# A change to a kernel

A Trainium2 kernel in raw Bass. Each change is traced through the code before it is run; then its result is given, and at the end why.

## The inputs

From the reference program:

~~~python
D_MODEL = 1024
BATCH = 1
SEQ = 256
DEPTH = 2
HEAD_DIM = 64
HEADS_PER_GROUP = 8
DILATION_GROUPS = ((128, 1), (512, 4), (2048, 16))
N_GROUPS = len(DILATION_GROUPS)
ATTN_WIDTH = N_GROUPS * HEADS_PER_GROUP * HEAD_DIM
ATTN_OUT_WIDTH = HEADS_PER_GROUP * HEAD_DIM
CONV_CH = D_MODEL
CONV_WIDTH = 31
D_FF = ((8 * D_MODEL // 3 + 255) // 256) * 256
IN_WIDTH = 3 * ATTN_WIDTH + 2 * CONV_CH + 2 * D_MODEL
ROPE_THETA = 10000.0
Q_BLOCK = 128
EPS = 1e-6
NEG = -1e30
MIX_WIDTH = D_MODEL
FOURIER_WIDTH = MIX_WIDTH // 2
N_HEADS = (MIX_WIDTH - FOURIER_WIDTH) // HEAD_DIM
N_KV_HEADS = 2
KV_GROUP = N_HEADS // N_KV_HEADS
WINDOW = 128
BLOCK = 128
D_FF_2 = 2816
CONV_WIDTH_2 = 3
Q_COLS = N_HEADS * HEAD_DIM
KV_COLS = N_KV_HEADS * HEAD_DIM
IN_COLS = FOURIER_WIDTH + Q_COLS + 2 * KV_COLS
_drawn_inputs = setup_inputs
def setup_inputs(seed=0):
    out = dict(first_inputs(seed))
    for name, value in second_inputs(seed + 1).items():
        if name != "x":
            out[name + "_2"] = value
    return out
def setup_inputs(seed=0):
    import zlib
    import numpy as np
    out = dict(_drawn_inputs(seed))
    spreads = {}
    factors = {'ffn1_norm': 3.976,
     'mix_norm': 4.738,
     'q_norm': 8.0,
     'k_norm': 8.0,
     'conv_ln_g': 3.813,
     'conv_ln_b': 3.227,
     'ffn2_norm': 4.735,
     'norm1_2': 3.7,
     'b_fourier_2': 3.787,
     'q_norm_2': 8.0,
     'k_norm_2': 8.0,
     'sink_2': 8.0,
     'g_fourier_out_2': 6.17,
     'g_attn_out_2': 5.374,
     'norm2_2': 5.554,
     'conv_b_2': 5.508}
    for name, (base, spread) in spreads.items():
        noise = np.random.default_rng([zlib.crc32(name.encode()), seed]).standard_normal(out[name].shape)
        drawn = base * np.exp(spread * noise) if base else spread * noise
        out[name] = __import__('jax').numpy.asarray(drawn.astype(out[name].dtype))
    for name, factor in factors.items():
        out[name] = (out[name] * factor).astype(out[name].dtype)
    return out
~~~

## The kernel

This version passes the check below. Parts that the changes do not touch are left out, as marked.

~~~python
import math
import numpy as np
import concourse.bass as bass
from concourse import mybir
F32 = mybir.dt.float32
F32R = mybir.dt.float32r
ALU = mybir.AluOpType
ACT = mybir.ActivationFunctionType
AX = mybir.AxisListType
P = 128
D = 1024
S = 256
KT = D // P
L = 2
DFF = 2816
JT = DFF // P
# ... lines 17 to 20 left out
TAPS = 31
HALF = TAPS // 2
EPS = 1e-6
NEG = -1e30
TAPS_GLU, TAPS_QK, TAPS_V, TAPS_HEAD = 7, 6, 8, 16
SLOTS = 3
# ... lines 27 to 40 left out
FFN2_0 = WOUT0 + 8
# ... lines 42 to 52 left out
P1 = {}
P2 = {}
def _columns(table, spec):
    at = 0
    for name, n in spec:
        table[name] = at
        at += n
    return at
NP1 = _columns(P1, [("ffn1", 8), ("mix", 8), ("ffn2", 8), ("final", 8), ("glu_b", 16), ("qk_b", 24),
                    ("gate_b", 16), ("qk_g", 6), ("conv_w", 8 * TAPS), ("conv_b", 8), ("ln_g", 8),
                    ("ln_b", 8), ("proj_b", 8)])
NP2 = _columns(P2, [("norm1", 8), ("q_g", 1), ("k_g", 1), ("sink", 8), ("four_b", 4), ("four_g", 4),
# ... lines 65 to 71 stand in the diff
GATE_BANKS = (2, 7)
# ... lines 73 to 85 left out
ADDED = tuple(range(QK0, QK0 + 12)) + tuple(range(GATE0, GATE0 + 6))
ADDED_IN = tuple(sum(c % SLOTS == s for c in ADDED) for s in range(SLOTS))
# ... lines 88 to 91 left out
class Count:
# ... lines 93 to 96 left out
    def at(self, name, ahead=0):
        v = self.n.get(name, 0) + ahead
        for reg, per in self.loops:
            if per.get(name, 0):
                v = reg * per[name] + v
        return v
    def up(self, name, k=1):
        self.n[name] = self.n.get(name, 0) + k
        self.followed.add(name)
        return self.at(name)
    def enter(self, reg, per):
        self.loops.append((reg, per))
        before = dict(self.n), self.followed
# ... lines 110 to 112 left out
        before = dict(self.n), self.followed
# ... lines 114 to 118 left out
    def leave(self, before, times):
        _, per = self.loops.pop()
        before, outer = before
# ... lines 122 to 127 left out
_FFN_LOOP = dict(hi=3, lo=3, pe=3, slot=3, load0=16, load1=16, load2=16, half=1, up=2, silu=2, prod=2,
                 hidhi=2, hid=2)
PER_FFN1 = dict(_FFN_LOOP)
# ... lines 131 to 134 left out
def _ffns(n):
    return dict(half=n * (PAIRS - 1), up=n * JT, silu=n * JT, prod=n * JT, hidhi=n * JT, hid=n * JT,
# ... lines 137 to 147 stand in the diff
    o=4, yc=4, asq=4, asum=1, astat=1, astd=1, uhi=2, uh=2, dft=1, ghi=4, g=4, seq=1, fhi=2, f=2, yf=2, fsum=1, fstat=1,
    fstd=1, mf=4, mixhi=4, mixh=4, wo=1, tap0=JT, conv3=JT, link=1 + 2 * 2 + 3 + 1 + 8 + 1 + 2 + 1 + 2 + 1 + 1 + JT)
class Semaphores:
    NAMES = ("const", "prmld", "gains", "xld0", "xld1", "xld2", "xld3", "load0a", "hi0a", "lo0a", "bv", "mask1", "mask2",
             "spread2", "hi", "lo", "pe", "x", "sq", "stat", "std", "h32", "hhi", "h", "prm", "silu", "prod", "hidhi", "hid",
             "half", "sig", "u", "z", "zg", "turn0", "turn1", "turn2", "zsq", "qstat", "qvar", "qstd", "qrstd", "qbc", "bg", "rot",
# ... lines 154 to 160 stand in the diff
    state = {"at": -(-nc.sbuf_base // 64) * 64}
    def sb(name, shape, dt, at=None):
        size = int(np.prod(shape[1:])) * 4
        if at is None:
            at = state["at"]
            state["at"] += -(-size // 64) * 64
        return nc.alloc_sbuf_tensor_at(name, shape, dt, offset=at)
# ... lines 168 to 172 left out
    h_lo = sb("h_lo", [P, KT, S], F32R)
# ... lines 174 to 179 stand in the diff
    prm_all = sb("prm_all", [P, L * (NP1 + NP2)], F32)
    prm = sb("prm", [P, max(NP1, NP2)], F32)
    qk_bg = sb("qk_bg", [P, 4 * QK_CHUNKS], F32)
    gate_hb = sb("gate_hb", [P, 16], F32)
    std = sb("std", [P, 2, S], F32)
    rstd = sb("rstd", [P, 2, S], F32)
    small = sb("small", [P, 96], F32)
    at_a = state["at"]
# ... lines 188 to 190 left out
    at_v = state["at"]
    v_sb = sb("v", [P, 2, GROUPS * 512], F32)
    hid_hi = sb("hid_hi", [P, 2, S], F32R, at_v)
    hid_lo = sb("hid_lo", [P, 2, S], F32R, at_v + 2048)
    silu_t = sb("silu_t", [P, 2, S], F32, at_v + 4096)
# ... lines 196 to 201 stand in the diff
    n_lo = sb("n_lo", [P, KT, S], F32R, at_u + KT * S * 4)
# ... lines 203 to 217 left out
    last_hi = sb("last_hi", [P, 2, S], F32R, at_t)
    last_lo = sb("last_lo", [P, 2, S], F32R, at_t + 2048)
    end_hi = sb("end_hi", [P, 2, S], F32R, at_t + 4096)
    end_lo = sb("end_lo", [P, 2, S], F32R, at_t + 6144)
# ... lines 222 to 228 left out
    epsv = sb("epsv", [P, S], F32, at_a + 14336)
    pt2 = sb("pt2", [P, 2, 4, P], F32, at_a + 16384)
    ya = sb("ya", [P, 4, S], F32, at_a + 20480)
# ... lines 232 to 237 stand in the diff
    c3 = sb("c3", [P, 2, 2, S], F32, at_a + 6144)
    g_hi = sb("g_hi", [P, 2, 2, 512], F32R, at_u)
    g_lo = sb("g_lo", [P, 2, 2, 512], F32R, at_u + 8192)
    yf = sb("yf", [P, 4, S], F32, at_u + 16384)
# ... lines 242 to 244 left out
    psum = nc.alloc_psum_tensor("bank", [P, 8, 512], F32)
    bank = [psum[:, i, :] for i in range(8)]
    ident = const[:, C["ident"]:C["ident"] + P]
# ... lines 248 to 254 stand in the diff
        return t.rearrange("p (j s) -> p j s", j=2)
    def natural(t):
        return t.rearrange("p (i e) -> p e i", e=2)
    def evens_first(t):
        return t.rearrange("p (e i) -> p e i", e=2)
    def sp_program(sp):
        cnt = Count({})
        def chunk(c, src, half):
            sp.wait_ge(sem["lo"], cnt.up("lo"))
            w = CW // 2 if half else CW
            sp.dma_start(raw[:, c % SLOTS, 0:w], src[:, 0:w]).then_inc(load[c % SLOTS], 16)
# ... lines 266 to 322 left out
    def pe_program(pe):
        cnt = Count(dict(lo=SLOTS))
        first = {}
        mm = nc.tensor.matmul
        def mm3(out, w_hi, w_lo, a_hi, a_lo, start=False):
# ... lines 328 to 330 left out
        def take(name, k=1):
            pe.wait_ge(sem[name], cnt.up(name, k))
        def tile(part, c, i, n=P):
            return part[:, c % SLOTS, i * P:i * P + n]
        def gates_and_values(t):
# ... lines 336 to 338 left out
            for k in range(KT):
# ... lines 340 to 347 left out
                for j in range(2):
# ... lines 349 to 355 stand in the diff
                take("lo")
            for k in range(nk):
                if by_halves and k == KT // 2:
                    take("lo")
                if added and k == KT // 2:
# ... lines 361 to 382 stand in the diff
            mm(bank[7][:, 0:S], ones, xsq[:, 0, :], start=True, stop=True).then_inc(sem["stat"], 1)
# ... lines 384 to 386 left out
        def down(c, first=False, of_hi=hid_hi, of_lo=hid_lo):
            take("lo")
            for k in range(2):
                take("hid")
# ... lines 391 to 397 stand in the diff
                for k in range(2):
# ... lines 399 to 413 stand in the diff
                pairs(cb + (4 if early else 3), bank[1], 0, KT, n_hi, n_lo, True)
                if not early:
                    down(cb + 4, first)
            pairs(cb, bank[0], 0, KT, n_hi, n_lo, True, ready="h", by_halves=by_halves)
            pairs(cb + 1, bank[1], 0, KT, n_hi, n_lo, True, stat_after=4 if by_halves else 2 if early else 3)
            cnt.up("sq", 4)
            times = PAIRS - 3 if early else PAIRS - 4
            two_tiles(True)
            with pe.Fori(0, times) as i:
                before = cnt.enter(i, per)
                two_tiles(False)
                cnt.leave(before, times)
            if early:
                c = cb + FFN_CHUNKS - 4
                take("up")
                pairs(c, bank[0], 0, KT, n_hi, n_lo, True)
# ... lines 430 to 436 stand in the diff
                    take("up")
# ... lines 438 to 444 stand in the diff
                take("z")
# ... lines 446 to 453 left out
            for c in spread_at(i):
                if c == 0:
                    take("qrstd")
                if c >= 2:
                    pe.wait_ge(sem["qk"], first["qk"] + c - 1)
# ... lines 459 to 507 left out
        def value_chunk(j, c, a_hi_all, a_lo_all, ready=None):
            g = j // 2
            take("lo")
            for k in range(4):
# ... lines 512 to 514 left out
                for st in range(2):
                    a_hi, a_lo = (t[:, kt, st * P:(st + 1) * P] for t in (a_hi_all, a_lo_all))
# ... lines 517 to 519 left out
        def both_stats():
            take("ssum")
            mm(bank[7][:, 0:S], ones, xsq[:, 0, :], start=True, stop=True)
            for st in range(2):
                last = mm(bank[6][:, st:st + 1], xsq[:, 0, st * P:(st + 1) * P], ones[:, 0:1], start=True, stop=True)
# ... lines 525 to 533 stand in the diff
                if j == 1:
# ... lines 535 to 585 left out
            for p in range(4):
                if p >= 2:
                    pe.wait_ge(sem["mix"], cnt.at("mix", p - 1))
                for e in range(2):
                    pairs(PROJ0 + 4 + 2 * p + e, bank[4 + p % 2], 4 * e, 4, s_hi, s_lo, e == 0,
# ... lines 591 to 597 stand in the diff
                for k in range(k0, k1):
                    if ready and k % 2 == 0:
# ... lines 600 to 628 left out
            last.then_inc(sem["stat"], 1)
# ... lines 630 to 686 left out
        def attention(h, quarter):
# ... lines 688 to 693 left out
            elif quarter == 4:
                values2(h)
# ... lines 696 to 703 stand in the diff
                    take("h")
                last = mm3(bank[0][:, 0:S], tile(hi, B_K, k), tile(lo, B_K, k), n_hi[:, k, :], n_lo[:, k, :], start=(k == 0))
            last.then_inc(sem["pe"], 1)
            def in_q0(quarter):
                if quarter == 2:
                    raw_stats()
# ... lines 710 to 721 stand in the diff
                    last = mm3(bank[0][:, st * P:(st + 1) * P], a_hi, a_lo, tile(hi, B_V, k), tile(lo, B_V, k),
# ... lines 723 to 751 left out
        def dft_part(c, k, st):
            a_hi, a_lo = (t[:, k, st * P:(st + 1) * P] for t in (f_hi, f_lo))
# ... lines 754 to 812 left out
                    mm(bank[4][:, 0:S], ones, ysq[:, 0, :], start=True, stop=True).then_inc(sem["fstat"], 1)
# ... lines 814 to 829 left out
                last.then_inc(sem["wo" if m == 0 else "pe"], 1)
# ... lines 831 to 845 left out
    def act_program(act):
        cnt = Count(dict(pe=SLOTS))
        now = {"x": x, "wide": sq}
        fn = nc.scalar.activation
        def take(name, k=1):
            act.wait_ge(sem[name], cnt.up(name, k))
        def split(c, half=False, added=False):
# ... lines 853 to 857 left out
            if added:
                act.wait_ge(sem["hi"], cnt.at("hi", 1))
                fn(lo[:, s, CW // 2:CW], hi[:, s, CW // 2:CW].bitcast(F32), ACT.Copy, scale=-1.0).then_inc(sem["minus"], 1)
            cnt.up("hi")
# ... lines 862 to 875 stand in the diff
        def scaled_high(p):
            take("h32")
            fn(n_hi[:, 2 * p:2 * p + 2, :], now["wide"][:, 2 * p:2 * p + 2, :], ACT.Copy).then_inc(sem["hhi"], 1)
        def squares(p):
            take("x")
            fn(xsq[:, 2 * p:2 * p + 2, :], now["x"][:, 2 * p:2 * p + 2, :], ACT.Square).then_inc(sem["sq"], 1)
        def projection(c0, half):
            for m in range(KT):
                split(c0 + m + 2, half(c0 + m + 2))
                take("pe")
# ... lines 886 to 895 stand in the diff
            take("up")
# ... lines 897 to 900 left out
        def last_hidden(u):
            take("prod")
            fn(last_hi[:, u, :], prod_t[:, u, :], ACT.Copy).then_inc(sem["hidhi"], 1)
# ... lines 904 to 916 stand in the diff
            with act.Fori(0, PAIRS - 2) as i:
                before = cnt.enter(i, PER_FFN1)
                split(cb + 4)
                silu1(0)
                take("pe")
                split(cb + 5)
                take("half")
                hidden(0)
                take("pe")
                split(cb + 6)
                silu1(1)
                take("pe")
                hidden(1)
                cnt.leave(before, PAIRS - 2)
            c = cb + FFN_CHUNKS - 4
            split(c + 2)
            silu1(0)
            last_hidden(0)
            split(c + 3)
            silu1(1)
            last_hidden(1)
            split(c + 4)
            split(c + 5)
            cnt.up("half")
            cnt.up("pe", 4)
        def qk_step1(i):
            take("pe")
            if i < 2 * QK_CHUNKS:
                src = bank[(QK0 + i) % 3]
                if i >= 3:
                    take("rope")
                for j in range(2):
                    t = qk_tile(i) + j
                    last = fn(zt[:, i % 3, 0, j, :], src[:, j * S:(j + 1) * S], ACT.Identity, scale=col(P1, "qk_g", qk_gain(i)),
                              bias=qk_bg[:, t:t + 1])
# ... lines 952 to 985 left out
        def first_inputs():
            scaled_high(0)
            first_high(0)
            scaled_high(1)
            first_high(1)
            scaled_high(2)
            scaled_high(3)
            act.wait_ge(load[1], 16)
            fn(hi[:, 1, :], raw[:, 1, :], ACT.Copy).then_inc(sem["hi"], 1)
            for p in range(4):
                squares(p)
            take("prm")
        def layer1(l):
# ... lines 999 to 1008 stand in the diff
            take("pe")
            split(VA0 + 3)
            take("pe")
            load_sqrt()
# ... lines 1013 to 1018 stand in the diff
                take("h32")
                fn(h_hi[:, 2 * p:2 * p + 2, :], sq[:, 2 * p:2 * p + 2, :], ACT.Copy).then_inc(sem["hhi"], 1)
# ... lines 1021 to 1090 left out
            def mix_high(p):
                take("mix")
                fn(h_hi[:, 2 * p:2 * p + 2, :], sq[:, 2 * p:2 * p + 2, :], ACT.Copy).then_inc(sem["mixhi"], 1)
# ... lines 1094 to 1096 left out
                split(PROJ0 + 9 + 2 * p, True)
# ... lines 1098 to 1104 stand in the diff
                last = fn(c3[:, u, e, :], ub[:, u, e, 0:S], ACT.Identity, scale=at(4 * e), bias=at(4 * e + 3))
# ... lines 1106 to 1121 left out
                def at(u):
                    return lambda q: prm[:, bass.ds(i * 16 + (P2["conv"] + 16 + 8 * u + q), 1)]
# ... lines 1124 to 1160 left out
        def head_inputs(i):
            take("pe")
            nt, at = (1, 0) if i == 0 else (2, 2 * i - 1)
            src = two(bank[i])[:, 0:nt, :]
# ... lines 1165 to 1169 left out
        def exps2(h):
            for i in range(4):
                take("nm")
                at = 4 * h + i
                src = p2[:, h % 2, i // 2, i % 2, 0:S + 1]
                fn(src, src, ACT.Exp, scale=-1.0, bias=nmx[:, at:at + 1], accum_out=den[:, at:at + 1]).then_inc(sem["p"], 1)
# ... lines 1176 to 1180 left out
        def y_out(h):
            act.wait_ge(sem["o"], cnt.at("o", 1))
            fn(ysq[:, h, :], bank[6][:, 0:S], ACT.Square).then_inc(sem["asq"], 1)
            fn(ya[:, h, :], bank[6][:, 0:S], ACT.Copy).then_inc(sem["yc"], 1)
        def dft_high(st, part):
            src = bank[st] if part == 0 else bank[(2, 7)[st]]
            fn(g_hi[:, st, part, :], src[:, :], ACT.Copy, scale=small[:, 94 + st:95 + st]).then_inc(sem["ghi"], 1)
        def mix_high(tiles, src):
# ... lines 1189 to 1207 stand in the diff
            split(B_DFT0)
# ... lines 1209 to 1255 left out
                last.then_inc(sem["yf"], 1)
            split(B_WO0 + 2)
            take("fstat")
            fn(std[:, 1, :], bank[4][:, 0:S], ACT.Sqrt, scale=1.0 / 512, bias=eps).then_inc(sem["fstd"], 1)
# ... lines 1260 to 1274 left out
        act.dma_start(prm[:, 0:KT], d["prm"][:, P1["ffn1"]:P1["ffn1"] + KT]).then_inc(sem["gains"], 16)
        for p in range(4):
            act.dma_start(x[:, 2 * p:2 * p + 2, :], d["x"][:, 2 * p:2 * p + 2, :]).then_inc(sem[f"xld{p}"], 16)
        act.dma_start(prm_all[:, :], d["prm"]).then_inc(sem["prmld"], 16)
        act.dma_start(const[:, :], d["const"][:, 0:C["mask1"]]).then_inc(sem["const"], 16)
# ... lines 1280 to 1283 left out
        for l in range(L):
# ... lines 1285 to 1294 stand in the diff
        now = {"x": x, "wide": sq}
        start = {}
        roped = {}
        def take(name, k=1):
            v.wait_ge(sem[name], cnt.up(name, k))
        def pe_after(c):
            return start["pe"] + (c + 1)
        def link(ins):
            ins.then_inc(sem["link"], 1)
            v.wait_ge(sem["link"], cnt.up("link"))
# ... lines 1305 to 1311 left out
            return v.tensor_tensor(out, full, high.bitcast(F32), ALU.subtract).then_inc(sem[name], 1)
# ... lines 1313 to 1329 stand in the diff
                return prm_all[:, at:at + 1]
            return col(table, gain, t)
        def scale_x(p, table, gain):
            take("x")
            for j in range(2):
                t = 2 * p + j
                last = v.tensor_scalar(now["wide"][:, t, :], now["x"][:, t, :], gain_of(table, gain, t), None, ALU.mult)
            last.then_inc(sem["h32"], 1)
        def scaled_low(p):
            take("hhi")
            low_part(n_lo[:, 2 * p:2 * p + 2, :], now["wide"][:, 2 * p:2 * p + 2, :], n_hi[:, 2 * p:2 * p + 2, :], "h")
# ... lines 1341 to 1344 left out
            v.tensor_tensor(xsq[:, 0, :], xsq[:, 0, :], xsq[:, 1, :], ALU.add).then_inc(sem["ssum"], 1)
# ... lines 1346 to 1348 left out
        def up(u, c, out):
            v.wait_ge(sem["pe"], c)
            v.tensor_tensor(out, two(bank[u][:, :]), rstd[:, 0, :].unsqueeze(1).broadcast_to([P, 2, S]), ALU.mult)\
                .then_inc(sem["up"], 1)
        def product(u, value_of):
            take("silu")
            v.tensor_tensor(prod_t[:, u, :], silu_t[:, u, :], value_of[:, u, 1, :], ALU.mult).then_inc(sem["prod"], 1)
# ... lines 1356 to 1361 left out
        def end_hidden(u):
            take("hidhi")
            low_part(end_lo[:, u, :], prod_t[:, u, :], end_hi[:, u, :], "hid")
# ... lines 1365 to 1370 stand in the diff
                    take("dpair")
                else:
                    v.wait_ge(sem["pe"], pe_after(c))
                add_to_x(2 + p, p, factor)
        def scaled_residual(c, factor, table, gain):
            for p in range(4):
                if p < 3:
                    take("dpair")
                else:
                    v.wait_ge(sem["pe"], pe_after(c))
                add_to_x(2 + p, p, factor)
                scale_x(p, table, gain)
# ... lines 1383 to 1394 stand in the diff
                if m % 2:
                    v.wait_ge(sem["pe"], pe_after(c0 + m))
# ... lines 1397 to 1400 left out
            v.wait_ge(sem["pe"], pe_after(c0 + KT - 1))
            add_to_x(OUT_BANKS[3], 3, factor)
# ... lines 1403 to 1419 stand in the diff
                split(cb + 4)
                up(0, i * 3 + after0, up_t[:, 0, :, :])
                product(0, up_t)
                split(cb + 5)
                hidden(0)
                split(cb + 6)
                up(1, i * 3 + (after0 + 2), up_t[:, 1, :, :])
                product(1, up_t)
                hidden(1)
                cnt.leave(before, PAIRS - 2)
            c = cb + FFN_CHUNKS - 4
            split(c + 2)
            up(0, pe_after(c), up_t[:, 0, :, :])
            product(0, up_t)
            split(c + 3)
            last_hidden(0)
# ... lines 1436 to 1446 stand in the diff
            both = zt[:, i % 3, :, :, :]
# ... lines 1448 to 1451 left out
        def qk_scale(c, late=False):
# ... lines 1453 to 1456 left out
            v.tensor_tensor(t, norm_of, t, ALU.mult).then_inc(sem["qk"], 1)
# ... lines 1458 to 1466 left out
        def conv_taps(u_done):
            for q in range(4):
                v.wait_ge(sem["u"], u_done + (2 * q + 2))
                before = [None, None]
                for k in range(TAPS):
                    for j in range(2):
                        t = 2 * q + j
                        src = upad[:, t, k:k + S]
# ... lines 1475 to 1477 left out
                        else:
                            v.wait_ge(sem["link"], before[j])
                            ins = v.scalar_tensor_tensor(cv[:, t, :], src, w, cv[:, t, :], ALU.mult, ALU.add)
                        if k < TAPS - 1:
                            ins.then_inc(sem["link"], 1)
# ... lines 1483 to 1486 left out
        def add_values(g, c, scale=None):
# ... lines 1488 to 1504 left out
        def first_inputs():
            def arrived(p):
                v.wait_ge(sem[f"xld{p}"], 16)
                v.sem_inc(sem["x"], 1)
                scale_x(p, P1, "ffn1")
            v.wait_ge(sem["gains"], 16)
            arrived(0)
            scaled_low(0)
            arrived(1)
            first_low(0)
            scaled_low(1)
            arrived(2)
            first_low(1)
            scaled_low(2)
            arrived(3)
            scaled_low(3)
            v.wait_ge(sem["hi"], 2)
# ... lines 1522 to 1539 stand in the diff
            take("std")
# ... lines 1541 to 1545 left out
            for p in range(4):
                n32 = sq[:, 2 * p:2 * p + 2, :]
                v.tensor_tensor(n32, n32, rstd[:, 0, :].unsqueeze(1).broadcast_to([P, 2, S]), ALU.mult)\
                    .then_inc(sem["h32"], 1)
# ... lines 1550 to 1651 left out
            for p in range(4):
                v.wait_ge(sem["pe"], pe_after(PROJ0 + 5 + 2 * p))
# ... lines 1654 to 1659 left out
                v.tensor_tensor(sq[:, 2 * p:2 * p + 2, :], t1[:, :, :], t2[:, :, :], ALU.add).then_inc(sem["mix"], 1)
                if p < 3:
                    split(PROJ0 + 8 + 2 * p, True)
                mix_low(p)
# ... lines 1664 to 1672 stand in the diff
                last = v.scalar_tensor_tensor(c3[:, u, e, :], ub[:, u, e, 1:S + 1], at(4 * e + 1), c3[:, u, e, :],
# ... lines 1674 to 1696 left out
                def at(u):
                    return lambda q: prm[:, bass.ds(i * 16 + (P2["conv"] + 16 + 8 * u + q), 1)]
# ... lines 1699 to 1779 left out
        def dft_low(st, part):
            take("ghi")
            src = bank[st] if part == 0 else bank[(2, 7)[st]]
# ... lines 1783 to 1787 left out
        def mix_half(i, src, gain, tiles):
            link(v.reciprocal(rstd[:, i, :], std[:, i, :]))
            for b in range(2):
                for t in (2 * b, 2 * b + 1):
                    last = v.scalar_tensor_tensor(src[:, t, :], src[:, t, :], col(P2, gain, t), rstd[:, i, :], ALU.mult, ALU.mult)
                last.then_inc(sem["mf"], 1)
# ... lines 1794 to 1800 left out
        def layer2(l):
            start["pe"] = cnt.at("pe")
            roped["rope"] = cnt.at("rope")
            v.tensor_copy(prm[:, 0:NP2], prm_all[:, L * NP1 + l * NP2:L * NP1 + (l + 1) * NP2]).then_inc(sem["prm"], 1)
            take("prm")
# ... lines 1806 to 1814 stand in the diff
            head_var(0)
# ... lines 1816 to 1820 left out
            v.wait_ge(sem["pe"], pe_after(B_V))
            for st in range(2):
                last = v.tensor_scalar(v2[:, st, :], bank[0][:, st * P:(st + 1) * P], small[:, 94 + st:95 + st], None, ALU.mult)
# ... lines 1824 to 1829 stand in the diff
            normed2(0, 0)
# ... lines 1831 to 1846 left out
            dft_low(0, 0)
# ... lines 1848 to 1853 stand in the diff
            normed2(3, 1)
# ... lines 1855 to 1862 left out
            v.tensor_tensor(ysq[:, 0, :], ysq[:, 0, :], ysq[:, 3, :], ALU.add).then_inc(sem["asum"], 1)
# ... lines 1864 to 1873 left out
            mix_half(1, yf, "four_g", 0)
            split(B_WO0 + 3, True)
            split(B_WO0 + 4, True)
            take("wo")
            pair_done(0)
            scaled_low(0)
            v.wait_ge(sem["pe"], pe_after(B_WO0 + 2))
            pair_done(1)
            split(B_FFN0)
            scaled_low(1)
            v.wait_ge(sem["pe"], pe_after(B_WO0 + 3))
            pair_done(2)
            v.wait_ge(sem["pe"], pe_after(B_WO0 + 4))
# ... lines 1887 to 1890 left out
            now["layer"] = l + 1
# ... lines 1892 to 1903 stand in the diff
            cnt.end(before, PER_LAYER2)
    def pool_program(pool):
        cnt = Count({})
        for l in range(L):
            layer = cnt.begin()
            for c in ADDED:
                pool.wait_ge(sem["minus"], cnt.up("minus"))
                pool.dma_start(lo[:, c % SLOTS, CW // 2:CW], d["w1"][l * CHUNKS1 + c][:, CW // 2:CW], accum_op=ALU.add)\
                    .then_inc(sem[f"added{c % SLOTS}"], 16)
            cnt.end(layer, dict(minus=len(ADDED)))
    with nc.Block() as block:
        @block.sync
        def _(sp):
            sp_program(sp)
            sp.wait_ge(sem["x"], 4 + L * (PER_LAYER1["x"] + PER_LAYER2["x"]))
# ... lines 1919 to 1921 left out
        def _(pe):
            pe_program(pe)
        @block.scalar
        def _(act):
            act_program(act)
        @block.vector
        def _(v):
            dve_program(v)
        @block.gpsimd
        def _(pool):
# ... lines 1932 to 1937 left out
def _pair_chunks(w, tile_pairs, k0=0, nk=None):
    t = _tiles(w, w.shape[0] // P, w.shape[1] // P)
    nk = nk or t.shape[0]
# ... lines 1941 to 1955 left out
def _constants():
# ... lines 1957 to 1973 left out
    for qt in range(2):
# ... lines 1975 to 1979 left out
        at = C["mask1"] + qt * 2 * S
        c[:, at:at + 2 * S] = np.where(np.concatenate(valid, axis=1), 0, NEG)
# ... lines 1982 to 1988 stand in the diff
    half = np.zeros((HD, ROWS * HD), np.float32)
# ... lines 1990 to 1995 left out
def _layout(i):
    w1, bv, prm = [], [], []
# ... lines 1998 to 2022 left out
        gains = np.concatenate([np.tile(i["q_norm"][l], (1, 2)), np.tile(i["k_norm"][l], (1, 2))]).T
# ... lines 2024 to 2042 left out
        wo = i["w_o_2"][l]
# ... lines 2044 to 2050 left out
        cw, cb = i["conv_w_2"][l], i["conv_b_2"][l]
# ... lines 2052 to 2070 left out
~~~

## The check

Each version is built for the chip and then run in the instruction-level simulator with its race detector on. The run must end, and the outputs must be finite and agree with the reference within bounds. A version can fail by a data race, a semaphore race, a deadlock, NaN or inf, wrong values, a read of memory that it has not written, or a refusal by the build. The simulator fills memory that was never written with NaN and refuses most reads of bytes that still belong to an earlier tile.

## Change 1, to the kernel above

~~~diff
--- before.py
+++ after.py
@@ -65,7 +65,7 @@
                     ("attn_g", 4), ("norm2", 8), ("conv", JT * 8)])
 C = {}
 NCONST = _columns(C, [("ident", P), ("ones", P), ("heads", P), ("rot", P), ("cos1", S), ("sin1", S),
-                      ("cos2", S), ("sin2", S), ("eps", 1),
+                      ("cos2", S), ("sin2", S), ("eps", 1), ("eps2", 1),
                       ("sums", 2 * HD - 2), ("mask1", 4 * S), ("mask2", 2 * S)])
 V_BANKS = ((0, 1), (2, 3), (0, 1))
 PROJ_BANKS = (0, 2, 3, 7)
@@ -137,11 +137,11 @@
                 dpair=3 * n)
 PER_LAYER1 = dict(
     _stream(CHUNKS1), **_ffns(2), minus=len(ADDED), added0=16 * ADDED_IN[0], added1=16 * ADDED_IN[1],
-    added2=16 * ADDED_IN[2], x=16, sq=16, stat=4, std=4, h32=16, hhi=16, h=16, prm=1,
+    added2=16 * ADDED_IN[2], x=12, sq=12, stat=3, std=3, h32=16, hhi=16, h=16, prm=1,
     bv=32, sig=8, u=8, z=12, qstat=12, qstd=2, qrstd=2, qbc=12, zg=12, turn0=4 * 64, turn1=4 * 64, turn2=4 * 64, rope=12, qk=12, bg=1, v=3, gate=8,
     s=16, nm=16, p=16, rd=8, pn=16, pt=16, ptc=16, o=8, yc=4, ythi=2, yth=2,
     conv=8, mu=1, cc=8, csq=4, cvar=1, cstd=1, cn=4, cs=4, cshi=4, csh=4, mix=4, mixhi=4, mixh=4,
-    ssum=3, link=2 * 3 + 1 + 2 * 2 + KT * (TAPS - 1) + 12 + 2 + 4)
+    ssum=3, link=2 * 3 + 2 * 2 + KT * (TAPS - 1) + 12 + 2 + 4)
 PER_LAYER2 = dict(
     _stream(CHUNKS2), **_ffns(1), x=8, sq=8, ssum=2, stat=2, std=2, h32=8, hhi=8, h=8, prm=1,
     z=3, zsq=3, qstat=2, qvar=2, qstd=2, qrstd=2, rot=3, rope=3, qbc=3, qk=3, v=1, s=4, nm=16, p=16, pn=8, pt=8, ptc=8,
@@ -154,7 +154,7 @@
              "rope", "qk", "v", "gate", "s", "nm", "p", "pt", "ptc", "o", "ythi", "yth", "conv", "mu", "cc", "csq", "cvar",
              "cstd", "cn", "cs", "cshi", "csh", "mix", "mixhi", "mixh", "link", "out", "up", "tap0", "dpair", "conv3",
              "uhi", "uh", "dft", "ghi", "g", "seq", "fhi", "f", "ssum", "rd", "pn", "yc", "asq", "asum", "astat", "astd",
-             "yf", "fsum", "fstat", "fstd", "mf", "wo", "minus", "added0", "added1", "added2")
+             "yf", "fsum", "fstat", "fstd", "mf", "wo", "fgain", "psq", "plink", "psum", "pstat", "pstd", "minus", "added0", "added1", "added2")
 def build(nc, d):
     sem = {n: nc.alloc_semaphore("s_" + n) for n in Semaphores.NAMES}
     load = [nc.alloc_semaphore(f"s_load{i}") for i in range(SLOTS)]
@@ -174,6 +174,7 @@
     sq = sb("sq", [P, KT, S], F32)
     const = sb("const", [P, C["mask1"]], F32)
     eps = const[:, C["eps"]:C["eps"] + 1]
+    eps2 = const[:, C["eps2"]:C["eps2"] + 1]
     at_m = state["at"]
     mask_f = sb("mask_f", [P, 2, 2 * S], F32)
     mask2 = sb("mask2", [P, 2, S], F32, at_m)
@@ -196,6 +197,7 @@
     prod_t = sb("prod_t", [P, 2, S], F32, at_v + 6144)
     up_t = sb("up_t", [P, 2, 2, S], F32, at_v + 8192)
     xsq = sb("xsq", [P, KT, S], F32, at_a + 16384)
+    psq = sb("psq", [P, KT, S], F32, at_a)
     at_u = state["at"]
     upad = sb("upad", [P, KT, UPW], F32)
     n_hi = sb("n_hi", [P, KT, S], F32R, at_u)
@@ -232,6 +234,7 @@
     zz = sb("zz", [P, 5, S], F32, at_v)
     r1 = sb("r1", [P, 2, S], F32, at_v + 5120)
     r2 = sb("r2", [P, 2, S], F32, at_v + 7168)
+    fin = sb("fin", [P, 2, S], F32, at_v + 9216)
     p2 = sb("p2", [P, 2, 2, 2, S + 4], F32, at_t + 2048)
     zsq2 = sb("zsq2", [P, 2, S], F32, at_t)
     ub = sb("ub", [P, 2, 2, S + 2], F32, at_a)
@@ -248,7 +251,7 @@
     ones = const[:, C["ones"]:C["ones"] + P]
     heads = const[:, C["heads"]:C["heads"] + P]
     rot = const[:, C["rot"]:C["rot"] + P]
-    nmx, den, rden, _, nsink = (small[:, 16 * i:16 * i + 16] for i in range(5))
+    nmx, den, rden, fgain, nsink = (small[:, 16 * i:16 * i + 16] for i in range(5))
     def col(table, name, i=0):
         return prm[:, table[name] + i:table[name] + i + 1]
     def two(t):
@@ -349,7 +352,8 @@
                     last = mm3(out[:, j * S:(j + 1) * S], tile(hi, c, 2 * k + j), tile(lo, c, 2 * k + j),
                                h_hi[:, k, :], h_lo[:, k, :], start=(k == 0 and j == 0))
             last.then_inc(sem["pe"], 1)
-        def pairs(c, out, k0, nk, a_hi, a_lo, start, ready=None, stat_after=None, by_halves=False, added=False):
+        def pairs(c, out, k0, nk, a_hi, a_lo, start, ready=None, stat_after=None, by_halves=False, added=False,
+                  final_after=None):
             if by_halves:
                 pe.wait_ge(sem["lo0a"], 1)
             else:
@@ -361,22 +365,17 @@
                     take(f"added{c % SLOTS}", 16)
                 if k == stat_after:
                     summed_stat()
+                if k == final_after:
+                    final_stat(bank[6][:, 0:S], 1)
                 if ready and k % 2 == 0:
                     take(ready)
                 for j in range(2):
                     last = mm3(out[:, j * S:(j + 1) * S], tile(hi, c, 2 * k + j), tile(lo, c, 2 * k + j),
                                a_hi[:, k0 + k, :], a_lo[:, k0 + k, :], start=start and k == 0 and j == 0)
             last.then_inc(sem["pe"], 1)
-        def stat_pair(p, squares):
-            take("sq")
-            for j in range(2):
-                last = mm(bank[7][:, 0:S], ones, squares[:, 2 * p + j, :], start=(p + j == 0),
-                          stop=(p == 3 and j == 1), skip_group_check=True)
-            if p == 3:
-                last.then_inc(sem["stat"], 1)
-        def spare_products(n):
-            for _ in range(n):
-                mm(bank[6][:, 0:S], ones, const[:, C["cos1"]:C["cos1"] + S], start=True, stop=True)
+        def final_stat(out, seam):
+            pe.wait_ge(sem["psum"], seam)
+            mm(out, ones, psq[:, 0, :], start=True, stop=True).then_inc(sem["pstat"], 1)
         def summed_stat():
             take("ssum")
             pe.wait_ge(sem["const"], 16)
@@ -391,7 +390,7 @@
                 for m in range(KT):
                     last = down_tile(c, k, m, of_hi, of_lo, start=first and k == 0 and m % 2 == 0)
                 last.then_inc(sem["half" if k == 0 else "pe"], 1)
-        def last_down(c, norm_follows, of_hi, of_lo):
+        def last_down(c, of_hi, of_lo):
             take("lo")
             take("hid", 2)
             for m in range(KT):
@@ -399,15 +398,10 @@
                     last = down_tile(c, k, m, of_hi, of_lo)
                 if m % 2:
                     last.then_inc(sem["dpair" if m < KT - 1 else "pe"], 1)
-                    if norm_follows and m >= 5:
-                        stat_pair((m - 5) // 2, sq)
-            if norm_follows:
-                stat_pair(2, sq)
-                stat_pair(3, sq)
-        def ffn(cb, per, early, norm_follows=False, by_halves=False):
+        def ffn(cb, per, early, by_halves=False, carried=False):
             def two_tiles(first):
                 take("up")
-                pairs(cb + 2, bank[0], 0, KT, n_hi, n_lo, True)
+                pairs(cb + 2, bank[0], 0, KT, n_hi, n_lo, True, final_after=4 if first and carried else None)
                 if early:
                     down(cb + 3, first)
                 take("up")
@@ -430,7 +424,7 @@
                 take("up")
                 pairs(c + 1, bank[1], 0, KT, n_hi, n_lo, True)
                 down(c + 2)
-                last_down(c + 3, norm_follows, last_hi, last_lo)
+                last_down(c + 3, last_hi, last_lo)
             else:
                 c = cb + FFN_CHUNKS - 7
                 for j in range(4):
@@ -438,7 +432,7 @@
                     pairs(c + j, bank[j % 2], 0, KT, n_hi, n_lo, True)
                 down(c + 4)
                 down(c + 5, False, last_hi, last_lo)
-                last_down(c + 6, norm_follows, end_hi, end_lo)
+                last_down(c + 6, end_hi, end_lo)
             cnt.up("up", 2)
         def qk_tail1(i):
             if 1 <= i <= 2 * QK_CHUNKS:
@@ -525,9 +519,7 @@
             last.then_inc(sem["stat"], 1)
         def layer1(l):
             first["qk"] = cnt.at("qk")
-            if l:
-                spare_products(15)
-            ffn(0, PER_FFN1, True, by_halves=l == 0)
+            ffn(0, PER_FFN1, True, by_halves=l == 0, carried=l > 0)
             cnt.up("sq", 4)
             for j in range(4):
                 value_chunk(j, VA0 + j, n_hi, n_lo, "h" if j < 2 else None)
@@ -591,7 +583,7 @@
                           ready="csh" if p == 0 else None)
             cnt.up("mix", 4)
             project(WOUT0)
-            ffn(FFN2_0, PER_FFN1, True, norm_follows=True)
+            ffn(FFN2_0, PER_FFN1, True)
         def project(c0):
             def part(m, k0, k1, ready=False):
                 c = c0 + m
@@ -696,8 +688,6 @@
         def layer2(l):
             first["qk"] = cnt.at("qk")
             first["rope"] = cnt.at("rope")
-            if l == 0:
-                spare_products(10)
             take("lo")
             for k in range(KT):
                 if k % 2 == 0:
@@ -710,12 +700,16 @@
                     head_stats(0)
                     turned(0)
             def in_q1(quarter):
+                if quarter == 1 and l == 0:
+                    final_stat(bank[0][:, S:2 * S], 2)
                 if quarter == 2:
                     head_stats(1)
                     turned(1)
             chunk_quarters(B_Q0, bank[1], in_q0)
             chunk_quarters(B_Q0 + 1, bank[2], in_q1)
             take("lo")
+            if l == 0:
+                pe.wait_ge(sem["pstd"], 2)
             for k in range(KT):
                 for st in range(2):
                     a_hi, a_lo = (t[:, k, st * P:(st + 1) * P] for t in (n_hi, n_lo))
@@ -862,14 +856,27 @@
         def load_sqrt():
             act.wait_ge(sem["const"], 16)
             fn(small[:, 90:91], eps, ACT.Sqrt)
-        def final_norm():
-            load_sqrt()
-            for p in range(4):
-                take("x")
-                fn(sq[:, 2 * p:2 * p + 2, :], x[:, 2 * p:2 * p + 2, :], ACT.Square).then_inc(sem["sq"], 1)
-            act.wait_ge(sem["const"], 16)
-            take("stat")
-            fn(std[:, 0, :], bank[7][:, 0:S], ACT.Sqrt, scale=1.0 / D, bias=eps).then_inc(sem["std"], 1)
+        def final_gains():
+            for l in range(L):
+                gains = slice(l * NP1 + P1["final"], l * NP1 + P1["final"] + KT)
+                fn(fgain[:, l * KT:(l + 1) * KT], prm_all[:, gains], ACT.Square).then_inc(sem["fgain"], 1)
+            act.wait_ge(sem["fgain"], L)
+            fn(fgain, fgain, ACT.Sqrt, bias=eps).then_inc(sem["fgain"], 1)
+        def fused_input(p, l):
+            scaled_high(p)
+            take("x")
+            if l == 0 and p == 0:
+                act.wait_ge(sem["fgain"], L + 1)
+            for t in (2 * p, 2 * p + 1):
+                out, src = xsq[:, t, :], x[:, t, :]
+                if l == L - 1:
+                    out, src = natural(out), evens_first(src)
+                last = fn(out, src, ACT.Square, scale=fgain[:, l * KT + t:l * KT + t + 1])
+            last.then_inc(sem["sq"], 1)
+            fn(psq[:, 2 * p:2 * p + 2, :], x[:, 2 * p:2 * p + 2, :], ACT.Square).then_inc(sem["psq"], 1)
+        def final_std(out, src, seam):
+            act.wait_ge(sem["pstat"], seam)
+            fn(out, src, ACT.Sqrt, scale=1.0 / D, bias=eps).then_inc(sem["pstd"], 1)
         def scaled_input(p):
             scaled_high(p)
             squares(p)
@@ -886,10 +893,10 @@
                 if m % 2 == 0 and m:
                     scaled_input(m // 2 - 1)
             scaled_input(3)
-        def scaled_std():
+        def scaled_std(floor=eps):
             load_sqrt()
             take("stat")
-            fn(std[:, 0, :], bank[7][:, 0:S], ACT.Sqrt, scale=1.0 / D, bias=eps).then_inc(sem["std"], 1)
+            fn(std[:, 0, :], bank[7][:, 0:S], ACT.Sqrt, scale=1.0 / D, bias=floor).then_inc(sem["std"], 1)
         def silu(u, gate_of):
             fn(silu_t[:, u, :], gate_of[:, u, 0, :], ACT.Silu).then_inc(sem["silu"], 1)
         def silu1(u):
@@ -904,13 +911,16 @@
         def end_hidden(u):
             take("prod")
             fn(end_hi[:, u, :], prod_t[:, u, :], ACT.Copy).then_inc(sem["hidhi"], 1)
-        def ffn1(cb):
+        def ffn1(cb, carried=False):
             split(cb + 2)
-            scaled_std()
+            scaled_std(eps2 if carried else eps)
             silu1(0)
             take("pe")
             split(cb + 3)
             hidden(0)
+            if carried:
+                load_sqrt()
+                final_std(std[:, 1, :], bank[6][:, 0:S], 1)
             silu1(1)
             take("pe")
             hidden(1)
@@ -999,10 +1009,10 @@
             if l == 0:
                 first_inputs()
             else:
+                for p in range(4):
+                    fused_input(p, l - 1)
                 take("prm")
-                for p in range(4):
-                    scaled_input(p)
-            ffn1(0)
+            ffn1(0, l > 0)
             for p in range(4):
                 scaled_input(p)
             split(VA0 + 2)
@@ -1013,6 +1023,8 @@
             take("stat")
             fn(std[:, 0, :], bank[7][:, 0:S], ACT.Sqrt, scale=1.0 / D, bias=eps)
             fn(small[:, 92:94], bank[6][:, 0:2], ACT.Sqrt, scale=1.0 / D, bias=eps).then_inc(sem["std"], 1)
+            if l == 0:
+                final_gains()
             split(VA0 + 4)
             take("pe")
             for p in range(4):
@@ -1098,7 +1110,6 @@
             mix_high(3)
             projection(WOUT0, half_chunk_1)
             ffn1(FFN2_0)
-            final_norm()
         def tap0(u, at):
             take("up")
             for e in range(2):
@@ -1189,19 +1200,25 @@
             for b in range(2):
                 take("mf")
                 high_part(h_hi[:, tiles + 2 * b:tiles + 2 * b + 2, :], src[:, 2 * b:2 * b + 2, :], "mixhi")
-        def layer2():
+        def layer2(l):
             for p in range(4):
-                scaled_input(p)
+                if l == 0:
+                    fused_input(p, L - 1)
+                else:
+                    scaled_input(p)
+            now["wide"] = x
             split(B_Q0 + 1)
             take("prm")
             head_inputs(0)
             load_sqrt()
             take("stat")
-            fn(small[:, 92:94], bank[4][:, 0:2], ACT.Sqrt, scale=1.0 / D, bias=eps).then_inc(sem["std"], 1)
+            fn(small[:, 92:94], bank[4][:, 0:2], ACT.Sqrt, scale=1.0 / D, bias=eps if l else eps2).then_inc(sem["std"], 1)
             split(B_V, True)
             split(B_U0)
             head_inputs(1)
             head_std(0)
+            if l == 0:
+                final_std(fin[:, 0, :], bank[0][:, S:2 * S], 2)
             split(B_U0 + 1)
             head_inputs(2)
             take("pe")
@@ -1285,10 +1302,11 @@
             before = cnt.begin()
             layer1(l)
             cnt.end(before, PER_LAYER1)
-        now["x"], now["wide"] = sq, x
+        now["x"] = sq
         for l in range(L):
             before = cnt.begin()
-            layer2()
+            now["wide"] = sq if l == 0 else x
+            layer2(l)
             cnt.end(before, PER_LAYER2)
     def dve_program(v):
         cnt = Count(dict(pe=SLOTS))
@@ -1313,17 +1331,34 @@
         def norm_low(p):
             take("hhi")
             low_part(h_lo[:, 2 * p:2 * p + 2, :], sq[:, 2 * p:2 * p + 2, :], h_hi[:, 2 * p:2 * p + 2, :], "h")
-        def final_norm(last_layer):
-            cnt.up("sq", 4)
-            take("std")
-            link(v.reciprocal(rstd[:, 0, :], std[:, 0, :]))
-            for p in range(4):
-                for t in (2 * p, 2 * p + 1):
-                    out, src, scale = x[:, t, :], x[:, t, :], rstd[:, 0, :]
-                    if last_layer:
-                        out, src, scale = natural(sq[:, t, :]), evens_first(src), evens_first(scale)
-                    last = v.scalar_tensor_tensor(out, src, col(P1, "final", t), scale, ALU.mult, ALU.mult)
-                last.then_inc(sem["x"], 1)
+        def final_sum(seam):
+            v.wait_ge(sem["psq"], 4 * seam)
+            for n, w in enumerate((4, 2)):
+                v.tensor_tensor(psq[:, 0:w, :], psq[:, 0:w, :], psq[:, w:2 * w, :], ALU.add).then_inc(sem["plink"], 1)
+                v.wait_ge(sem["plink"], 3 * (seam - 1) + n + 1)
+            v.tensor_tensor(psq[:, 0, :], psq[:, 0, :], psq[:, 1, :], ALU.add).then_inc(sem["psum"], 1)
+        def final_rstd(out, src, seam):
+            v.wait_ge(sem["pstd"], seam)
+            v.reciprocal(out, src).then_inc(sem["plink"], 1)
+            v.wait_ge(sem["plink"], 3 * seam)
+        def final_scale(l, rstd_f, tiles):
+            for t in tiles:
+                at = l * NP1 + P1["final"] + t
+                out, part, scale = x[:, t, :], x[:, t, :], rstd_f
+                if l == L - 1:
+                    out, part, scale = natural(sq[:, t, :]), evens_first(part), evens_first(scale)
+                v.scalar_tensor_tensor(out, part, prm_all[:, at:at + 1], scale, ALU.mult, ALU.mult)
+        def fused_scale(p, l):
+            take("x")
+            at = l * NP1 + P1["final"]
+            next_at = (l + 1) * NP1 + P1["ffn1"] if l < L - 1 else L * NP1 + P2["norm1"]
+            for t in (2 * p, 2 * p + 1):
+                out, part = sq[:, t, :], x[:, t, :]
+                if l == L - 1:
+                    out, part = natural(out), evens_first(part)
+                last = v.tensor_scalar(out, part, prm_all[:, at + t:at + t + 1], prm_all[:, next_at + t:next_at + t + 1],
+                                       ALU.mult, ALU.mult)
+            last.then_inc(sem["h32"], 1)
         def gain_of(table, gain, t):
             if table is P2 and gain == "norm1":
                 at = L * NP1 + now["layer"] * NP2 + P2["norm1"] + t
@@ -1365,6 +1400,17 @@
         def add_to_x(b, p, factor):
             part = now["x"][:, 2 * p:2 * p + 2, :]
             v.scalar_tensor_tensor(part, two(bank[b][:, :]), factor, part, ALU.mult, ALU.add).then_inc(sem["x"], 1)
+        def fused_residual(c, factor, l):
+            for p in range(4):
+                if p < 3:
+                    take("dpair")
+                else:
+                    v.wait_ge(sem["pe"], pe_after(c))
+                add_to_x(2 + p, p, factor)
+                fused_scale(p, l)
+                if p:
+                    scaled_low(p - 1)
+            scaled_low(3)
         def residual(c, factor):
             for p in range(4):
                 if p < 3:
@@ -1383,12 +1429,6 @@
                 if p:
                     scaled_low(p - 1)
             scaled_low(3)
-        def prepare(table, gain):
-            for p in range(4):
-                scale_x(p, table, gain)
-                if p:
-                    scaled_low(p - 1)
-            scaled_low(3)
         def projection(c0, half, factor, table, gain):
             for m in range(KT - 1):
                 split(c0 + m + 2, half(c0 + m + 2))
@@ -1403,17 +1443,21 @@
             scale_x(3, table, gain)
             split(c0 + KT + 1, half(c0 + KT + 1))
             scaled_low(3)
-        def ffn1(cb, gain=None):
+        def ffn1(cb, l, gain=None, carried=False):
             summed_squares()
             split(cb + 2)
             scaled_rstd()
             up(0, pe_after(cb), up_t[:, 0, :, :])
+            if carried:
+                final_sum(1)
             product(0, up_t)
             split(cb + 3)
             hidden(0)
             up(1, pe_after(cb + 1), up_t[:, 1, :, :])
             product(1, up_t)
             hidden(1)
+            if carried:
+                final_rstd(rstd[:, 1, :], std[:, 1, :], 1)
             with v.Fori(0, PAIRS - 2) as i:
                 after0 = pe_after(cb + 2)
                 before = cnt.enter(i, PER_FFN1)
@@ -1436,11 +1480,13 @@
             up(1, pe_after(c + 1), up_t[:, 1, :, :])
             product(1, up_t)
             last_hidden(1)
+            if carried:
+                final_scale(l - 1, rstd[:, 1, :], range(KT))
             split(c + 4)
             if gain:
                 scaled_residual(c + 3, 0.5, P1, gain)
             else:
-                residual(c + 3, 0.5)
+                fused_residual(c + 3, 0.5, l)
             split(c + 5)
         def rope1(i, turns):
             take(f"turn{i % 3}", 64)
@@ -1522,18 +1568,16 @@
             v.tensor_tensor(lo[:, 1, :], raw[:, 1, :], hi[:, 1, :].bitcast(F32), ALU.subtract).then_inc(sem["lo"], 1)
             v.wait_ge(sem["prmld"], 16)
             v.tensor_copy(prm[:, 0:NP1], prm_all[:, 0:NP1]).then_inc(sem["prm"], 1)
-            take("prm")
+            v.wait_ge(sem["prm"], 1)
         def layer1(l):
             start["pe"] = cnt.at("pe")
-            if l == 0:
-                first_inputs()
-            else:
-                v.wait_ge(sem["x"], cnt.at("x", 4))
+            if l:
                 v.tensor_copy(prm[:, 0:NP1], prm_all[:, l * NP1:(l + 1) * NP1]).then_inc(sem["prm"], 1)
                 take("prm")
-                prepare(P1, "ffn1")
+            else:
+                cnt.up("prm")
             roped["rope"] = cnt.at("rope")
-            ffn1(0, "mix")
+            ffn1(0, l, "mix", carried=l > 0)
             summed_squares()
             split(VA0 + 2)
             split(VA0 + 3)
@@ -1664,9 +1708,7 @@
                 if p < 3:
                     split(PROJ0 + 9 + 2 * p, True)
             projection(WOUT0, half_chunk_1, 0.5, P1, "ffn2")
-            ffn1(FFN2_0)
-            cnt.up("x", 4)
-            final_norm(l == L - 1)
+            ffn1(FFN2_0, l)
         def conv3(u, at):
             take("tap0")
             for e in range(2):
@@ -1806,9 +1848,11 @@
             link(v.tensor_scalar(nsink[:, 0:HEADS], prm[:, P2["sink"]:P2["sink"] + HEADS], -1.0, None, ALU.mult))
             summed_squares()
             split(B_Q0 + 1)
+            if l == 0:
+                final_sum(2)
             rope2(0)
             take("std")
-            v.tensor_scalar(epsv[:, :], bank[3][:, 0:S], EPS / D, EPS * EPS, ALU.mult, ALU.add)
+            v.tensor_scalar(epsv[:, :], bank[3][:, 0:S], EPS / D, EPS * EPS if l else EPS * EPS * EPS, ALU.mult, ALU.add)
             link(v.reciprocal(small[:, 94:96], small[:, 92:94]))
             split(B_V, True)
             split(B_U0)
@@ -1824,6 +1868,8 @@
             last.then_inc(sem["v"], 1)
             head_var(1)
             if l == 0:
+                final_rstd(fin[:, 1, :], fin[:, 0, :], 2)
+                final_scale(L - 1, fin[:, 1, :], range(2))
                 v.wait_ge(sem["mask2"], 16)
             scaled_min2(0)
             rope2(2)
@@ -1848,6 +1894,8 @@
             dft_low(1, 0)
             split(B_WF)
             scaled_min2(3)
+            if l == 0:
+                final_scale(L - 1, fin[:, 1, :], range(2, KT))
             dft_low(0, 1)
             dft_low(1, 1)
             normed2(3, 0)
@@ -1892,12 +1940,12 @@
             ffn2(B_FFN0)
         v.sem_inc(sem["lo"], SLOTS)
         cnt.up("hi", 2)
+        first_inputs()
         for l in range(L):
             before = cnt.begin()
             layer1(l)
             cnt.end(before, PER_LAYER1)
         now["x"], now["wide"], now["layer"] = sq, x, 0
-        prepare(P2, "norm1")
         for l in range(L):
             before = cnt.begin()
             layer2(l)
@@ -1982,7 +2030,7 @@
         q = (qt * P + i)[:, None]
         at = C["mask2"] + qt * S
         c[:, at:at + S] = np.where(np.abs(q - np.arange(S)[None, :]) <= 128, 0, NEG)
-    c[:, C["eps"]] = EPS
+    c[:, C["eps"]], c[:, C["eps2"]] = EPS, EPS * EPS
     c[:, C["sums"] + HD - 2:C["sums"] + HD] = (i[:, None] // HD == np.arange(2)[None, :])
     return c
 def _spread():
~~~

### Trace

1. Hunks in order.
- `C`: adds column `eps2`. `PER_LAYER1`: x, sq 16→12, stat, std 4→3, link one less. Six semaphores are added.
- Buffers: `psq` at `at_a` (8 KiB), `fin` at `at_v + 9216` (2 KiB), `fgain` = `small[:, 48:64]`.
- PE: `stat_pair` and `spare_products` go; `final_stat` writes bank 6 in layer1 and bank 0 columns 256:512 in layer2; the V products wait for `pstd` 2.
- ACT: `final_norm` goes; `final_gains`, `fused_input`, `final_std` come; the std bias becomes `eps2` at seams.
- DVE: `final_norm` and `prepare` go; `final_sum`, `final_rstd`, `final_scale`, `fused_scale`, `fused_residual` come; `first_inputs` moves before the loop; `epsv` gets EPS³ for l == 0.

2. Algebra. Does dropping the explicit normalisation change values? With y = x·r·g, the next norm needs mean((xg)²) + eps·mean(x²) + eps². `final_gains` makes fgain = sqrt(g² + eps), so the Square with `scale=fgain` gives g²x² + eps·x², and `bias=eps2` adds eps². That is exact. The q/k floor is then eps·(mean + eps²): `EPS / D` on the sum plus EPS³. It agrees.

3. Counts. x is raised 4 in `first_inputs`, then 4 (ffn1), 4 (projection), 4 (fused) per layer: 4 + 24 + 16 = 44, and SP waits for 4 + 2·(12 + 8) = 44. h32 is 4 outside, then mix, n32, ffn2, fused = 16. `prm` is raised once per layer; for l == 0 `cnt.up("prm")` accounts for it while `first_inputs` waits for 1. sq: three `summed_squares`, 12. ACT takes x 13..16 in `fused_input` at l = 1, which are layer 0's fused adds. The counts hold.

4. Seam 1 progress. DVE runs `up(0)`, `final_sum(1)` (psq ≥ 4, plink 1, 2, then psum 1), then `product(0)`. PE waits for psum 1 in the middle of chunk cb+2, whose `lo` came from the earlier `split(cb + 2)`. ACT's `final_std` after `hidden(0)` needs only pstat 1. DVE's `final_rstd` waits for pstd 1, plink 3. No cycle. At seam 2 the values are psq 8, plink 4, 5, 6, psum 2, pstat 2, pstd 2. `final_sum(2)` stands after `split(B_Q0 + 1)`, before anything that depends on V. No cycle there either.

5. Banks. Bank 6 in the ffn: `add_to_x` uses banks 2..5, `up` 0 and 1, the ordinary stat bank 7, so bank 6 was only touched by the removed `spare_products`. In layer2 `final_stat` uses `start=True` in bank 0, clearing bits there, but K's accumulation has ended by then. Could ACT's `head_inputs(0)` still read bank 0? The `head_stats(0)` call in q0 stands between; its waits are left out. V then waits for pstd 2, after ACT has read the statistic.

6. New operands. `fgain` is written after `take("prm")` and read after `fgain` ≥ 3 at its first use. `fused_scale` has two fp32 [P,1] scalars of one dtype. `fin` spans `at_v` 9216..11264, behind `r2` (7168..9216); it aliases `up_t`, used in ffns only, as printed. Other tenants of `at_a` are partly left out.

7. Writes to x in the carried ffn. `final_scale(l - 1, rstd[:, 1, :], range(KT))` rewrites x[:, 0..7, :] in place. Are the ACT readers done? `fused_input` reads x for xsq, then for psq, and DVE awaited psq 4. Closed by `v.wait_ge(sem["psq"], 4 * seam)`.

8. The next reader of x: is it ordered after those writes? The DVE stream at l = 1 is: `last_hidden(1)`, eight `scalar_tensor_tensor` of `final_scale` with no `then_inc`, `split(c + 4)`, `take("dpair")`, `add_to_x(2, 0, 0.5)`, which reads and rewrites x tiles 0 and 1. What can the waits between prove?
- dpair is raised by `last_down(c + 3)`, which needs `lo` of chunk c+3 and two `hid`. Both come from DVE instructions issued before `final_scale`.
- `split(c + 4)` sits after it; its subtract can signal `lo`, but no printed wait of DVE before the add depends on that `lo`. Its own input is ACT's `hi`, and ACT's `split(c + 4)` stands after `last_hidden(1)`, which needs prod, again earlier. The body of DVE's split is left out.
So no semaphore path runs from `final_scale`'s write of x[:, 0:2] to the add's read.

9. Does same-engine order suffice? The Trainium skill's VectorE page states that the DRAIN does not make a same-engine read-after-write safe without a semaphore; it also says one intervening DVE op removed the stale read in its measurement. Here six later scales and a split intervene, so the silicon value is likely right. The check is a race detector, however. `conv_taps` alternates two tiles, so one op lies between dependents, and still waits for `before[j]`; the new `final_sum` and `final_rstd` also wait on `plink`. This access lacks such an edge. For p ≥ 1, `scale_x` takes x of the previous add, and that wait closes tiles 2..7. Only p = 0 is exposed.

10. The replaced code: old `final_norm` raised x on its writes, and layer1 had `v.wait_ge(sem["x"], cnt.at("x", 4))` before reading x. That ordering went with the removed block, and `final_scale` got no replacement.

11. Layer2's `final_scale` writes sq in two parts, tiles 0..1 and 2..7. The next `add_to_x` on sq comes after later DVE work whose products PE consumes (`wo`), so `take("wo")` carries the order. ACT's reads of sq in `scaled_high` precede psq 8. Closed.

12. Weighing. Values, counts, progress and banks hold as printed. The one unclosed place is the add to x tiles 0 and 1 after `final_scale` at l = 1, present on every run since the instruction streams are fixed. The forecast is a data race there; the remaining doubt is whether the detector credits in-order DVE execution with intervening instructions.

Verdict before the run: it fails with a data race (chance of passing: 36 in 100).

### Result

The version failed with a data race.

~~~text
RaceCondition: Single-core race (core 0)
READ(x_52) without proper synchronization with prior op WRITE(x_52) which is DVE instruction #837, but this READ is only synchronized with DVE instructions through #836.
Prior Instruction I-14744 : DVE TensorScalarPtr out=[dt.float32@x_52_set:[[2048, 128], [1, 256]]] in=[dt.float32@x_52_set:[[2048, 128], [1, 256]], dt.float32@prm_all_59_set+24:[[1176, 128], [1, 1]], dt.float32@rstd_64_set+256:[[512, 128], [1, 256]]] op0=AluOpType.mult reverse0=False op1=AluOpType.mult reverse1=False apply_transpose=False is_tensor_scalar_addr=False is_scalar_tensor_tensor=True is_tensor_tensor_scan=False negate_second_output=False 
Current Instruction I-14755 : DVE TensorScalarPtr wait:S[s_dpair]>=7 out=[dt.float32@x_52_set:[[2048, 128], [1, 512]]] in=[dt.float32@bank_set+1024:[[4096, 128], [1, 512]], 0.5, dt.float32@x_52_set:[[2048, 128], [1, 512]]] op0=AluOpType.mult reverse0=False op1=AluOpType.add reverse1=False apply_transpose=False is_tensor_scalar_addr=False is_scalar_tensor_tensor=True is_tensor_tensor_scan=False negate_second_output=False  update:S[s_x]++1
~~~

## Trying a fix

Step 8 found this fault: write I-14744, DVE #837, is `final_scale` on x tile 0 at l = 1, and read I-14755 is `add_to_x(2, 0, 0.5)` on tiles 0 and 1, synchronized only through #836. The repair supplies a completion count and wait inside `final_scale`.

~~~diff
--- before.py
+++ after.py
@@ -155,5 +155,5 @@
              "cstd", "cn", "cs", "cshi", "csh", "mix", "mixhi", "mixh", "link", "out", "up", "tap0", "dpair", "conv3",
              "uhi", "uh", "dft", "ghi", "g", "seq", "fhi", "f", "ssum", "rd", "pn", "yc", "asq", "asum", "astat", "astd",
-             "yf", "fsum", "fstat", "fstd", "mf", "wo", "fgain", "psq", "plink", "psum", "pstat", "pstd", "minus", "added0", "added1", "added2")
+             "yf", "fsum", "fstat", "fstd", "mf", "wo", "fgain", "psq", "plink", "psum", "pstat", "pstd", "fscaled", "minus", "added0", "added1", "added2")
 def build(nc, d):
     sem = {n: nc.alloc_semaphore("s_" + n) for n in Semaphores.NAMES}
@@ -1342,5 +1342,5 @@
             v.reciprocal(out, src).then_inc(sem["plink"], 1)
             v.wait_ge(sem["plink"], 3 * seam)
-        def final_scale(l, rstd_f, tiles):
+        def final_scale(l, rstd_f, tiles, done):
             for t in tiles:
                 at = l * NP1 + P1["final"] + t
@@ -1348,5 +1348,7 @@
                 if l == L - 1:
                     out, part, scale = natural(sq[:, t, :]), evens_first(part), evens_first(scale)
-                v.scalar_tensor_tensor(out, part, prm_all[:, at:at + 1], scale, ALU.mult, ALU.mult)
+                last = v.scalar_tensor_tensor(out, part, prm_all[:, at:at + 1], scale, ALU.mult, ALU.mult)
+            last.then_inc(sem["fscaled"], 1)
+            v.wait_ge(sem["fscaled"], done)
         def fused_scale(p, l):
             take("x")
@@ -1482,5 +1484,5 @@
             last_hidden(1)
             if carried:
-                final_scale(l - 1, rstd[:, 1, :], range(KT))
+                final_scale(l - 1, rstd[:, 1, :], range(KT), 1)
             split(c + 4)
             if gain:
@@ -1870,5 +1872,5 @@
             if l == 0:
                 final_rstd(fin[:, 1, :], fin[:, 0, :], 2)
-                final_scale(L - 1, fin[:, 1, :], range(2))
+                final_scale(L - 1, fin[:, 1, :], range(2), 2)
                 v.wait_ge(sem["mask2"], 16)
             scaled_min2(0)
@@ -1896,5 +1898,5 @@
             scaled_min2(3)
             if l == 0:
-                final_scale(L - 1, fin[:, 1, :], range(2, KT))
+                final_scale(L - 1, fin[:, 1, :], range(2, KT), 3)
             dft_low(0, 1)
             dft_low(1, 1)
~~~

The last scale of each call raises `fscaled`, and DVE waits for 1, 2 and 3 at the three calls, so every later access to x or sq follows the writes. DVE waits only on its own issued instruction, so no cycle arises, and no per-layer count changes. One more semaphore is allocated. The larger risk is a later race that the first hid, likely in the aliased buffers `psq` and `fin`, some of whose neighbours are left out. Chance of passing: 80 in 100.

The patched version passed the check.

The pass confirms that the missing Vector self-edge was the fault, and the check finds no other fault in the patched version. The patch cures the fault for the check; it was not run on a chip. "every later access to x or sq follows the writes" holds for Vector accesses and for what waits on them. Waits 2 and 3 add order that later edges already gave.

## Why change 1 failed

The deciding rule behind the message is that Vector program order alone does not order a read after a write: it takes an explicit drain between them, or a wait that rests on an increment made by the write or by a later Vector compute instruction. Before the change, `final_norm` raised x on its writes and layer1 waited for that count. The VectorE page measured one intervening Vector instruction as removing the stale read, and at least six scales intervene here, so a chip is likely unharmed (not run).

On a chip. Only the checker objects to this; by the code and the pages no harm to the result on a chip follows (not run).

The trace in hindsight. Step 8 decided it, and step 10 correctly named the lost x increment and wait. The result settles the doubt that steps 9 and 12 weigh: the detector does not credit in-order DVE execution with intervening instructions. Step 8 left the body of DVE's split unseen; the message shows that no wait there covered the scale. Step 5 rested on left-out `head_stats` waits, and step 6 on left-out tenants of `at_a`; the patched version keeps both accesses and passes, which speaks for them in the simulator. Step 11's closure is also supported by the printed `link(v.reciprocal(rstd[:, i, :], std[:, i, :]))` in `mix_half`, a DVE self-wait after both layer2 parts of `final_scale`, so the waits for 2 and 3 were not needed for the add to sq.

To carry over. When a Vector write is moved on its queue or loses its semaphore increment, check that an explicit drain stands before the next Vector read of those bytes, or a wait that rests, directly or through other engines, on an increment made by the write or by a later Vector compute instruction, not only on earlier work.
